# A change to a kernel

A Trainium2 kernel in Tile for eight cores. Each change is traced through the code before it is run; then its result is given, and at the end why.

## The inputs

From the reference program:

~~~python
D_MODEL = 1024
BATCH = 1
SEQ = 1024
DEPTH = 1
ATT_HEADS = 6
ATT_HEAD_DIM = 64
ATT_WIDTH = ATT_HEADS * ATT_HEAD_DIM
IDX_HEADS = 4
IDX_DIM = 64
TOPK_MAX = 256
QBLOCK = 32
POOL_GROUPS = 4
POOL_GROUP_DIM = 64
POOL_WIDTH = POOL_GROUPS * POOL_GROUP_DIM
POOL_WINDOWS = (2, 4, 8, 16)
GLA_HEADS = 4
GLA_DK = 48
GLA_DV = 96
GLA_KEY_WIDTH = GLA_HEADS * GLA_DK
GLA_VAL_WIDTH = GLA_HEADS * GLA_DV
GLA_GATE_RANK = 16
GLA_TAU = 16.0
GLA_CHUNK = 64
MIX_WIDTH = ATT_WIDTH + POOL_WIDTH + GLA_VAL_WIDTH
EPS = 1e-6
IN_SPLITS = (
    ATT_WIDTH, ATT_WIDTH, ATT_WIDTH, ATT_WIDTH,
    IDX_HEADS * IDX_DIM, IDX_DIM, IDX_HEADS,
    POOL_WIDTH, POOL_WIDTH,
    GLA_KEY_WIDTH, GLA_KEY_WIDTH, GLA_VAL_WIDTH,
    GLA_GATE_RANK, GLA_VAL_WIDTH,
)
IN_WIDTH = sum(IN_SPLITS)
kernel_name = "hybrid_dsa_pool_gla_parallel"
_drawn_inputs = setup_float32
def setup_float32(seed: int = 0) -> dict:
    key = jax.random.key(0)
    ks = jax.random.split(key, 12)
    f32 = jnp.float32
    x = jax.random.normal(ks[0], (BATCH, SEQ, D_MODEL), f32)
    norm_g = 1.0 + 0.05 * jax.random.normal(ks[1], (DEPTH, D_MODEL), f32)
    w_in = jax.random.normal(ks[2], (DEPTH, D_MODEL, IN_WIDTH), f32) * D_MODEL ** -0.5
    att_q_gain = 1.0 + 0.05 * jax.random.normal(ks[3], (DEPTH, ATT_HEAD_DIM), f32)
    att_k_gain = 1.0 + 0.05 * jax.random.normal(ks[4], (DEPTH, ATT_HEAD_DIM), f32)
    pool_w = jax.random.normal(ks[5], (DEPTH, POOL_GROUPS, POOL_GROUP_DIM, POOL_GROUP_DIM), f32) * POOL_GROUP_DIM ** -0.5
    pool_scale = 1.0 + 0.1 * jax.random.normal(ks[6], (DEPTH, POOL_WIDTH), f32)
    gla_w_gate = jax.random.normal(ks[7], (DEPTH, GLA_GATE_RANK, GLA_KEY_WIDTH), f32) * GLA_GATE_RANK ** -0.5
    gla_b_gate = 0.1 * jax.random.normal(ks[8], (DEPTH, GLA_KEY_WIDTH), f32)
    gla_out_gain = 1.0 + 0.05 * jax.random.normal(ks[9], (DEPTH, GLA_DV), f32)
    w_out = jax.random.normal(ks[10], (DEPTH, MIX_WIDTH, D_MODEL), f32) * MIX_WIDTH ** -0.5
    return {"x": x, "norm_g": norm_g, "w_in": w_in, "att_q_gain": att_q_gain,
            "att_k_gain": att_k_gain, "pool_w": pool_w, "pool_scale": pool_scale,
            "gla_w_gate": gla_w_gate, "gla_b_gate": gla_b_gate,
            "gla_out_gain": gla_out_gain, "w_out": w_out}
def setup_float32(seed=0):
    import zlib
    import numpy as np
    out = dict(_drawn_inputs(seed))
    spreads = {}
    factors = {'att_q_gain': 8.0,
     'att_k_gain': 8.0,
     'gla_b_gate': 3.658,
     'gla_out_gain': 3.138,
     'pool_scale': 3.318}
    for name, (base, spread) in spreads.items():
        noise = np.random.default_rng([zlib.crc32(name.encode()), seed]).standard_normal(out[name].shape)
        drawn = base * np.exp(spread * noise) if base else spread * noise
        out[name] = __import__('jax').numpy.asarray(drawn.astype(out[name].dtype))
    for name, factor in factors.items():
        out[name] = (out[name] * factor).astype(out[name].dtype)
    return out
def setup_inputs():
    return {k: jnp.asarray(v).astype(jnp.bfloat16) for k, v in setup_float32(0).items()}
~~~

## The kernel

This version passes the check below. Parts that the changes do not touch are left out, as marked.

~~~python
import numpy as np
import concourse.bass as bass
import concourse.tile as tile
from concourse import mybir, masks
from concourse.kernels.custom_comms.operand import DstId, remote_transfer
from concourse.libnrt import (
    TRN2_NUM_CORES_PER_NODE,
    PhysicalAddress,
    get_dma_mask_from_physical,
    logical_to_physical_core_id,
)
DBG = ()
BF = mybir.dt.bfloat16
F32 = mybir.dt.float32
ALU = mybir.AluOpType
ACT = mybir.ActivationFunctionType
AX = mybir.AxisListType
GROUPS = [list(range(8))]
NEG = -1.0e30
NBIS = 11
EPS = 1e-6
WINDOWS = (2, 4, 8, 16)
def input_shard_spec():
    return {"x": (None, ("core_a", "core_b", "hbm"), None)}
def _tables():
    import ml_dtypes
    bf = ml_dtypes.bfloat16
    p = np.arange(128)
    small = np.zeros((8, 128, 91), np.float32)
    band = np.zeros((8, 128, 8, 128), np.float32)
    for c in range(8):
        t = c * 128 + p
        small[c, :, 0] = t
        small[c, :, 1] = np.where(t < 256, -1e29, 3e38)
        below = 1.001 / np.sqrt(np.maximum(t - 254.0, 1.0))
        width = below + 1.001 / 16
        small[c, :, 74] = width / 2 - below
        small[c, :, 75:91] = width[:, None] * 2.0 ** -(np.arange(16) + 1.0)
        for cp in range(8):
            small[c, :, 2 + cp] = 0.0 if cp < c else NEG
            for j in range(8):
                small[c, :, 10 + cp * 8 + j] = 1.0 if cp < j < c else 0.0
        for g, w in enumerate(WINDOWS):
            for tt in range(128):
                cnt = min(c * 128 + tt + 1, w)
                for s in range(tt - w + 1, tt + 1):
                    if s >= 0:
                        band[c, s, g, tt] += 1.0 / cnt
                    elif c > 0:
                        band[c, 128 + s, 4 + g, tt] += 1.0 / cnt
                band[c, tt, g, tt] -= 1.0
    s = p[:, None]
    t = p[None, :]
    mats = np.zeros((128, 4, 128), np.float32)
    mats[:, 0] = ((s <= t).astype(np.float32) - (s <= 63)) / 16
    mats[:, 1] = (s <= t) / 16.0
    mats[:, 2] = -mats[:, 0]
    mats[:, 3] = (s > t) / 16.0
    tri = (s <= t).astype(np.float32)
    return small, band.astype(bf), mats, tri.astype(bf)
def _routes(node_id_4):
    phys = [logical_to_physical_core_id(lg, node_id_4, trn_type="TRN2") for lg in range(TRN2_NUM_CORES_PER_NODE)]
    res = {}
    for lg, ps in enumerate(phys):
        root = phys[lg - lg % 8]
        res[ps] = (lg % 8, root, get_dma_mask_from_physical(ps, root) & 0xFFFF)
    return res
def kernel(tc, ins, outs):
    nc = tc.nc
    V, S, G, T = nc.vector, nc.scalar, nc.gpsimd, nc.tensor
# ... lines 71 to 77 left out
    mats_d = nc.inline_tensor(mats_np, name="matstab")
    tri_d = nc.inline_tensor(tri_np, name="tritab")
    E = mybir.EngineType
    with tc.sbuf_pool(name="sb", bufs=1) as sb, tc.psum_pool(name="ps", bufs=1) as ps, \
            tc.manual_schedule(engines={E.PE, E.Activation, E.DVE, E.SP}):
        def t_(shape, dt, name):
            return sb.tile(shape, dt, name=name)
        def big(dt=F32, shape=(128, 1024)):
            return ps.tile(list(shape), dt, name="bigp", tag="bigp", bufs=3)
        def sml(shape, dt=F32):
            return ps.tile(list(shape), dt, name="smlp", tag="smlp", bufs=2)
        def dbg(name, ap, dt=None):
            if name in DBG:
                d = nc.dram_tensor("dbg_" + name, list(ap.shape), dt or F32)
                nc.sync.dma_start(out=d[:], in_=ap)
# ... lines 93 to 96 left out
        def wtile(n, name):
            return sb.tile([128, 8, n], BF, name=name, tag=name)
        def wload(w, o, c0, n):
            nc.sync.dma_start(out=w[:, :, o:o + n], in_=w_in[:, c0:c0 + n].rearrange("(k p) c -> p k c", p=128))
# ... lines 101 to 108 left out
        w_k = wtile(384, "w_k")
        wload(w_k, 0, 384, 384)
        spid = nc.sync.partition_id()
        small = t_([128, 91], F32, "small")
# ... lines 113 to 117 left out
        for half in range(2):
# ... lines 119 to 126 left out
        ident = t_([128, 128], BF, "ident")
# ... lines 128 to 130 left out
        iota = sb.tile([128, 1024], F32, name="iota", tag="iota")
# ... lines 132 to 134 left out
        half = t_([128, 1], F32, "half")
        V.memset(half[:], 0.5)
        mhalf = t_([128, 8], F32, "mhalf")
# ... lines 138 to 145 left out
        ggr = t_([128, 32], BF, "ggr")
# ... lines 147 to 151 left out
        A = t_([128, 4, 128], BF, "A")
        gst = t_([128, 326], F32, "gst")
        gcf = t_([128, 8], F32, "gcf")
        def warm_pe(n, o=None):
            o = big() if o is None else o
            for _ in range(n):
                T.matmul(o[:, 0:512], zeros[:, 0:128], zeros[:], start=True, stop=True)
        warm_pe(5)
        junk = sb.tile([128, 1024], BF, name="junk", tag="junk")
        ssq = t_([128, 1], F32, "ssq")
        rstd = t_([128, 1], F32, "rstd")
        hr = t_([128, 1], F32, "hr")
        rsc = t_([128, 1], F32, "rsc")
        r64 = t_([128, 1], F32, "r64")
        xh = t_([128, 8, 128], BF, "xh")
# ... lines 167 to 196 left out
        def pj(o, w, c0, n, xs, first, last):
            for k in range(8):
                T.matmul(o, xs[:, k, :], w[:, k, c0:c0 + n], start=(first and k == 0), stop=(last and k == 7))
        def proj(o, w, c0, n):
            pj(o, w, c0, n, xh, True, True)
        def gather(dst, src, pat, stream=None):
            with tc.collective(replica_groups=GROUPS, shared_outs=[dst], sems=1, stream=stream) as cc:
                (recv,) = cc.sems
                inc = cc.remote_dma_broadcast_einops(dst, src, remote_sem=recv, repeat=pat)
                cc.wait_inc(recv, inc, acquire=[dst])
        pik = big(shape=(128, 68))
        piq_ = big()
        ikr = t_([128, 128], BF, "ikr")
        ikT = t_([128, 128], BF, "ikT")
        iw = t_([128, 4], F32, "iw")
        gab = t_([128, 192], F32, "gab")
        gmn = t_([128, 192], F32, "gmn")
        ggT = t_([32, 128], BF, "ggT")
        pj(pik[:], w_idx, 256, 68, xh, True, False)
        pj(piq_[:, 0:256], w_idx, 0, 256, xh, True, False)
        pgg = sml([128, 16])
        proj(pgg[:], w_gg, 0, 16)
        S.activation(ggr[:, 0:16], pgg[:], ACT.Copy, scale=rstd[:])
        pj(pik[:], w_idx, 256, 68, xl, False, True)
        V.tensor_scalar(ikr[:, 0:64], pik[:, 0:64], rstd[:], None, ALU.mult)
        V.scalar_tensor_tensor(ikr[:, 64:128], pik[:, 0:64], rstd[:], ikr[:, 0:64], ALU.mult, ALU.subtract)
        S.copy(iw[:], pik[:, 64:68])
        tpg = sml([32, 128], BF)
        T.transpose(tpg[:], ggr[:], ident[:])
        S.copy(ggT[:], tpg[:])
        for k in range(4):
            T.matmul(piq_[:, 0:256], xl[:, k, :], w_idx[:, k, 0:256], start=False, stop=False)
        tpk = sml([128, 128], BF)
        T.transpose(tpk[:], ikr[:], ident[:])
        V.tensor_copy(ikT[:], tpk[:])
        for k in range(4, 8):
            T.matmul(piq_[:, 0:256], xl[:, k, :], w_idx[:, k, 0:256], start=False, stop=(k == 7))
        pgz = sml([128, 192])
        T.matmul(pgz[:], ggT[0:17, :], wg[:], start=True, stop=True)
        ikall = t_([128, 8, 128], BF, "ikall")
        with tc.high_priority():
            gather(ikall[:], ikT[:], "R p f -> S p R f")
        w_v = wtile(384, "w_v")
        V.tensor_copy(w_v[0:1, 0, 0:1], ikT[0:1, 0:1])
        wload(w_v, 0, 768, 384)
        w_gla = wtile(768, "w_gla")
        wload(w_gla, 0, 2372, 768)
        w_q = wtile(384, "w_q")
        wload(w_q, 0, 0, 384)
        mats = t_([128, 4, 128], F32, "mats")
        nc.sync.dma_start(out=mats[:], in_=mats_d[:])
        triones = t_([128, 1024], BF, "triones")
        G.memset(triones[:, 128:1024], 1.0)
        tri = triones[:, 0:128]
        nc.sync.dma_start(out=tri, in_=tri_d[:])
        w_puz = wtile(512, "w_puz")
        wload(w_puz, 0, 1860, 512)
# ... lines 254 to 256 left out
        for e in range(2):
            nc.sync.dma_start(out=pw[e * 64:e * 64 + 64, :, e * 64:e * 64 + 64],
                              in_=ins["pool_w"][0].rearrange("(j e) c d -> e c j d", e=2)[e])
        mixb = t_([128, 256], BF, "mixb")
        nc.sync.dma_start(out=mixb[:], in_=ins["pool_scale"][0].partition_broadcast(128))
        ogain = t_([128, 96], BF, "ogain")
        nc.sync.dma_start(out=ogain[:], in_=ins["gla_out_gain"][0].partition_broadcast(128))
        iqr = t_([128, 4, 2, 2, 64], BF, "iqr")
        piq = piq_[:, 0:256].rearrange("p (h d) -> p h d", h=4)
        for dup in range(2):
            S.copy(iqr[:, :, 0, dup, :], piq)
        for dup in range(2):
            V.tensor_sub(iqr[:, :, 1, dup, :], piq, iqr[:, :, 0, dup, :])
        S.activation(gab[:], pgz[:], ACT.Abs)
        S.copy(gmn[:], pgz[:])
        G.tensor_scalar(gmn[:], gmn[:], 0.0, None, ALU.min)
        S.activation(gab[:], gab[:], ACT.Exp, scale=-1.0)
        S.activation(gab[:], gab[:], ACT.Ln, bias=1.0)
        G.tensor_tensor(glog[:, :, 0:48], gmn[:].rearrange("p (h d) -> p h d", h=4), gab[:].rearrange("p (h d) -> p h d", h=4), ALU.subtract)
        iqT = t_([128, 8, 128], BF, "iqT")
        pkv = big()
        for k in range(4):
            T.matmul(pkv[:, 0:384], xh[:, k, :], w_k[:, k, :], start=(k == 0), stop=False)
        for q in range(2):
            tpq = sml([128, 4, 128], BF)
            for i in range(4):
                T.transpose(tpq[:, i, :], iqr[:, 2 * q + i // 2, i % 2, :, :].rearrange("p a d -> p (a d)"), ident[:])
            V.tensor_copy(iqT[:, q * 4:q * 4 + 4, :], tpq[:])
        for k in range(4, 8):
            T.matmul(pkv[:, 0:384], xh[:, k, :], w_k[:, k, :], start=False, stop=(k == 7))
        V.tensor_scalar(hr[:], rstd[:], 0.5, None, ALU.mult)
        V.tensor_scalar(rsc[:], rstd[:], 48 ** -0.5, None, ALU.mult)
        V.scalar_tensor_tensor(r64[:], rstd[:], 1.0 / 64, rstd[:], ALU.mult, ALU.mult)
        ksq = t_([128, 6, 64], F32, "ksq")
        S.activation(ksq[:].rearrange("p h d -> p (h d)"), pkv[:, 0:384], ACT.Square)
        cneg = sb.tile([128, 1024], F32, name="cneg", tag="cneg")
        V.tensor_scalar(cneg[:], iota[:], small[:, 0:1], NEG, ALU.is_gt, ALU.mult)
        qkg = t_([128, 1], F32, "qkg")
        V.scalar_tensor_tensor(qkg[:], qg[:], 0.125, kg[:], ALU.mult, ALU.mult)
        km = t_([128, 6], F32, "km")
        V.reduce_sum(km[:], ksq[:], axis=AX.X)
        V.tensor_scalar(km[:], km[:], r64[:], EPS, ALU.mult, ALU.add)
        with tc.high_priority():
            G.tensor_tensor(km[:], km[:], mhalf[:, 0:6], ALU.pow)
        kr = t_([128, 6, 64], BF, "kr")
        score = t_([128, 1024], F32, "score")
        ikflat = ikall[:].rearrange("p r f -> p (r f)")
        sps = {}
        def s_mm(h):
            sps[h] = sp = big()
            for c in range(2):
                for l in range(2):
                    T.matmul(sp[:, c * 512:(c + 1) * 512], iqT[:, 2 * h + l, :], ikflat[:, c * 512:(c + 1) * 512], start=(l == 0), stop=(l == 1))
        rls = {}
        def s_relu(h):
            rls[h] = sb.tile([128, 1024], F32, name="rl", tag="rl", bufs=3)
            S.activation(rls[h][:], sps[h][:], ACT.Relu)
        su = sb.tile([128, 1024], F32, name="su", tag="su")
        def s_acc(h):
            if h == 0:
                V.tensor_scalar(su[:], rls[h][:], iw[:, 0:1], None, ALU.mult)
            else:
                V.scalar_tensor_tensor(su[:], rls[h][:], iw[:, h:h + 1], su[:], ALU.mult, ALU.add)
        s_mm(0)
        s_mm(1)
        s_relu(0)
        s_relu(1)
        s_acc(0)
        s_mm(2)
        s_relu(2)
        s_acc(1)
        s_mm(3)
        s_relu(3)
        s_acc(2)
        for k in range(8):
            T.matmul(pkv[:, 512:896], xh[:, k, :], w_v[:, k, :], start=(k == 0), stop=(k == 7))
        S.activation(warm[:], ones_f[:], ACT.Exp)
        s_acc(3)
        ssc = t_([128, 1], F32, "ssc")
        S.activation(junk[:], su[:], ACT.Square, accum_out=ssc[:])
        sroot = t_([128, 1], F32, "sroot")
        with tc.high_priority():
            G.tensor_tensor(sroot[:], ssc[:], half[:], ALU.pow)
        V.tensor_add(score[:], su[:], cneg[:])
        V.tensor_scalar(km[:], km[:], rstd[:], None, ALU.mult)
        V.tensor_tensor(kr[:], pkv[:, 0:384].rearrange("p (h d) -> p h d", h=6), km[:].unsqueeze(2).to_broadcast([128, 6, 64]), ALU.mult)
        F = {}
        def p_k():
            F["tpk3"] = tpk3 = sml([128, 3, 128], BF)
            for j in range(3):
                T.transpose(tpk3[:, j, :], kr[:, 2 * j:2 * j + 2, :].rearrange("p h d -> p (h d)"), ident[:])
        def f_v():
            S.activation(vview[:, :, 0:64], pkv[:, 512:896].rearrange("p (h d) -> p h d", h=6), ACT.Copy, scale=rstd[:])
        def f_k():
            S.copy(kv[:, 0:384].rearrange("p (j f) -> p j f", j=3), F["tpk3"][:])
            with tc.high_priority():
                gather(KV[:], kv[:], "R p f -> S p R f", "kv")
        KV = t_([128, 8, 774], BF, "KV")
        zz = sb.tile([128, 1024], BF, name="zz", tag="bh", bufs=2)
        sgn = t_([128, 1], F32, "sgn")
        G.tensor_scalar(zz[:], score[:], 0.0, None, ALU.is_equal)
        KT = KV[:, :, 0:384]
        VA = KV[:, :, 384:774]
        dbg("score", score[:])
        gqk = t_([128, 2, 192], F32, "gqk")
        gv = t_([128, 4, 96], BF, "gv")
        def p_g():
            F["pg"] = pg = big()
            warm_pe(4, pg)
            proj(pg[:, 512:896], w_gla, 0, 384)
            proj(pg[:, 0:384], w_gla, 384, 384)
        def f_gq():
            S.activation(gqk[:, 0, :], F["pg"][:, 512:704], ACT.Copy, scale=rsc[:])
            S.activation(gqk[:, 1, :], F["pg"][:, 704:896], ACT.Copy, scale=rstd[:])
        def f_sign():
            S.activation(junk[:], score[:], ACT.Sign, accum_out=sgn[:])
            with tc.high_priority():
                G.tensor_scalar(qb[:], sgn[:], 2.0 ** -101, 256.0 * 2.0 ** -100, ALU.mult, ALU.add)
        def f_gv():
            S.activation(gv[:].rearrange("p h d -> p (h d)"), F["pg"][:, 0:384], ACT.Copy, scale=rstd[:])
        eb = t_([128, 4, 192], F32, "eb")
        def p_mats():
            F["pb"] = pb = big()
            for m in range(4):
                o0 = (m // 2) * 512 + (m % 2) * 192
                T.matmul(pb[:, o0:o0 + 192], mats[:, m, :], glog[:, :, 0:48], start=True, stop=True)
        def f_eb():
            S.activation(eb[:].rearrange("p (b m) f -> p b (m f)", b=2), F["pb"][:].rearrange("p (b f) -> p b f", b=2)[:, :, 0:384], ACT.Exp)
            with tc.high_priority():
                for m in (3, 2, 0, 1):
                    G.tensor_tensor(qk_t[:, m, :, 0:48], gqk[:, m // 2, :].rearrange("p (h d) -> p h d", h=4), eb[:, m, :].rearrange("p (h d) -> p h d", h=4), ALU.mult)
        def p_state():
            F["pS"] = pS = sml([128, 196])
            for h in range(4):
                j, e = h // 2, h % 2
                T.matmul(pS[e * 64:e * 64 + 64, j * 96:j * 96 + 96], qk_t[:, 3, h, :], gv[:, h, :], start=True, stop=True)
            for j in range(2):
                T.matmul(pS[:, 192 + j:193 + j], glog[:, 2 * j:2 * j + 2, :], ones_f[:], start=True, stop=True)
        def f_state():
            pS = F["pS"]
            S.copy(gst[:, 0:192], pS[:, 0:192])
            S.activation(gst[:, 192:194], pS[:, 192:194], ACT.Copy, scale=1.0 / 16)
        GS = t_([128, 8, 326], F32, "GS")
        def f_gsgather():
            with tc.high_priority():
                gather(GS[:], gst[:], "R p f -> S p R f", "gs")
        qkT = t_([128, 1, 2, 128], BF, "qkT")
        def p_qkt():
            F["tpt"] = tpt = sml([128, 6, 128], BF)
            for i in range(3):
                for j in range(2):
                    T.transpose(tpt[:, (4, 0, 2)[i] + j, :], qk_t[:, (2, 0, 1)[i], 2 * j:2 * j + 2, :].rearrange("p h d -> p (h d)"), ident[:])
        def f_qkt():
            tpt = F["tpt"]
            ktv = ktT[:].rearrange("p (j e) f -> p j e f", e=2)
            for e in range(2):
                S.copy(ktv[e * 64:e * 64 + 64, :, e, :], tpt[e * 64:e * 64 + 64, 4:6, :])
        def f_qkt2():
            S.copy(qkT[:, 0], F["tpt"][:, 0:2, :])
            qiv = qiT[:].rearrange("p (j e) f -> p j e f", e=2)
            for e in range(2):
                S.copy(qiv[e * 64:e * 64 + 64, :, e, :], F["tpt"][e * 64:e * 64 + 64, 2:4, :])
        def p_A():
            F["pA"] = pA = sml([128, 4, 128])
            for h in range(4):
                j, e = h // 2, h % 2
                T.matmul(pA[0:64, h, :], ktT[:, h, 0:64], qkT[:, 0, j, :], start=True, stop=True)
                T.matmul(pA[64:128, h, 64:128], ktT[:, h, 64:128], qkT[:, 0, j, 64:128], start=True, stop=True)
        As = sb.tile([128, 4, 128], BF, name="As", tag="junk")
        def f_As():
            S.copy(As[0:64, :, :], F["pA"][0:64, :, :])
            S.copy(As[64:128, :, 64:128], F["pA"][64:128, :, 64:128])
        def f_A():
            G.tensor_tensor(A[0:64, :, :], As[0:64, :, :], tri[0:64, :].unsqueeze(1).to_broadcast([64, 4, 128]), ALU.mult)
            G.tensor_tensor(A[64:128, :, 64:128], As[64:128, :, 64:128], tri[64:128, 64:128].unsqueeze(1).to_broadcast([64, 4, 64]), ALU.mult)
# ... lines 432 to 434 left out
        qr = t_([128, 6, 64], BF, "qr")
        def p_q():
            F["pqu"] = pqu = big()
            proj(pqu[:, 0:384], w_q, 0, 384)
        def p_pu():
            proj(F["pqu"][:, 512:768], w_puz, 0, 256)
        def f_q():
            S.copy(qs[:], F["pqu"][:, 0:384])
            with tc.high_priority():
                G.tensor_tensor(qsq[:].rearrange("p h d -> p (h d)"), qs[:], qs[:], ALU.mult)
        def f_q2():
            V.reduce_sum(qm[:], qsq[:], axis=AX.X)
            with tc.high_priority():
                G.tensor_scalar(qm[:], qm[:], r64[:], EPS, ALU.mult, ALU.add)
                G.tensor_tensor(qm[:], qm[:], mhalf[:, 0:6], ALU.pow)
                G.tensor_scalar(qm[:], qm[:], rstd[:], None, ALU.mult)
                G.tensor_tensor(qr[:], qs[:].rearrange("p (h d) -> p h d", h=6), qm[:].unsqueeze(2).to_broadcast([128, 6, 64]), ALU.mult)
        def p_qT():
            F["tpq3"] = tpq3 = sml([128, 3, 128], BF)
            for j in range(3):
                T.transpose(tpq3[:, j, :], qr[:, 2 * j:2 * j + 2, :].rearrange("p h d -> p (h d)"), ident[:])
        def f_qT():
            tpq3 = F["tpq3"]
            for e in range(2):
                S.activation(qT[e * 64:e * 64 + 64, :, e, :], tpq3[e * 64:e * 64 + 64, :, :], ACT.Copy, scale=qkg[e * 64:e * 64 + 64, :])
        pu = gst[:, 198:326].bitcast(BF)
        def f_pu():
            S.activation(pu, F["pqu"][:, 512:768], ACT.Copy, scale=rstd[:])
        th = sb.tile([128, 1024], F32, name="th", tag="cneg")
        gate = t_([128, 1024], BF, "gate")
        def p_pz():
            F["pgt"] = pgt = big()
            proj(pgt[:, 384:512], w_puz, 256, 128)
            proj(pgt[:, 512:640], w_puz, 384, 128)
        def p_az():
            proj(F["pgt"][:, 0:384], w_z, 0, 384)
        def p_gz():
            proj(F["pgt"][:, 640:1024], w_z, 384, 384)
        zc = sb.tile([128, 1024], F32, name="zc", tag="iota")
        gzo = t_([128, 4, 96], BF, "gzo")
        azg = t_([128, 384], BF, "azg")
        def f_tanh():
            S.activation(th[:], F["pgt"][:], ACT.Tanh, scale=hr[:])
            S.activation(zc[:], F["pgt"][:], ACT.Copy, scale=hr[:])
        def g_pz():
            G.tensor_tensor(th[:, 384:640], th[:, 384:640], zc[:, 384:640], ALU.mult)
            G.tensor_tensor(gate[:, 384:640], th[:, 384:640], zc[:, 384:640], ALU.add)
            G.tensor_tensor(y[:, 384:640], ysc[:, 0:256], gate[:, 384:640], ALU.mult)
        def g_az():
            G.tensor_tensor(th[:, 0:384], th[:, 0:384], zc[:, 0:384], ALU.mult)
            G.tensor_tensor(azg[:], th[:, 0:384], zc[:, 0:384], ALU.add)
        def g_gz():
            G.tensor_tensor(th[:, 640:1024], th[:, 640:1024], zc[:, 640:1024], ALU.mult)
            G.tensor_tensor(gate[:, 640:1024], th[:, 640:1024], zc[:, 640:1024], ALU.add)
            G.tensor_tensor(gzo[:], gate[:, 640:1024].rearrange("p (h d) -> p h d", h=4), ogain[:].unsqueeze(1).to_broadcast([128, 4, 96]), ALU.mult)
        pre = sb.tile([128, 1024], F32, name="pre", tag="rl", bufs=3)
        zT = sb.tile([128, 8, 128], BF, name="zT", tag="pT", bufs=2)
        qb = t_([128, 1], F32, "qb")
        quota = t_([128, 1], F32, "quota")
        score2 = sb.tile([128, 1024], F32, name="score2", tag="su")
        def p_zero():
            F["tpz"] = tpz = sml([128, 8, 128], BF)
            for r in range(8):
                T.transpose(tpz[:, r, :], zz[:, r * 128:(r + 1) * 128], ident[:])
        def f_zero():
            S.copy(zT[:], F["tpz"][:])
        def p_cnt():
            F["cnt"] = cnt = big()
            for r in range(8):
                for c0, c1 in ((r * 128, 512), (max(512, r * 128), 1024)):
                    if c0 < c1:
                        T.matmul(cnt[:, c0:c1], zT[:, r, :], triones[:, c0 - r * 128:c1 - r * 128], start=(r == 0), stop=(r == (3 if c1 == 512 else 7)))
        def f_mix():
            V.tensor_tensor(pw[:].rearrange("p j f -> p (j f)"), pw[:].rearrange("p j f -> p (j f)"), mixb[:], ALU.mult)
        def f_zero2():
            S.activation(quota[:], F["cnt"][:, 1023:1024], ACT.Identity, scale=-(2.0 ** -101), bias=qb[:])
            S.activation(pre[:], F["cnt"][:], ACT.Relu, scale=2.0 ** -100, bias=quota[:])
            with tc.high_priority():
                G.tensor_tensor(score2[:], score[:], pre[:], ALU.subtract)
        y = t_([128, 1024], BF, "y")
        yT = t_([128, 8, 128], BF, "yT")
        hsel = t_([128, 256], BF, "hsel")
# ... lines 517 to 526 left out
        def g_halo():
            G.tensor_copy(hsel[96:128, :], GS[96:128, bass.ds(prev, 1), 198:326].bitcast(BF).rearrange("p a f -> p (a f)"))
        def g_wl():
            for j in range(2):
                G.tensor_tensor(wx[:, j], small[:, 10:74].rearrange("p (a b) -> p b a", a=8),
                                GS[:, :, 192 + j:193 + j].to_broadcast([128, 8, 8]), ALU.mult)
            for n in (4, 2, 1):
                G.tensor_tensor(wx[:, :, 0:n], wx[:, :, 0:n], wx[:, :, n:2 * n], ALU.add)
            G.tensor_tensor(wl[:], wx[:, :, 0], small[:, 2:10].unsqueeze(1).to_broadcast([128, 2, 8]), ALU.add)
        def g_wlexp():
            S.activation(wl[:], wl[:], ACT.Exp)
        def g_carry():
            for j in range(2):
                G.tensor_tensor(gsc[:, :, j, :], GSv[:, 0:7, j, :], wl[:, j, 0:7].unsqueeze(2).to_broadcast([128, 7, 96]), ALU.mult)
        def g_pool():
            pp = sml([128, 2, 128])
            for j in range(2):
                for e in range(2):
                    g = 2 * j + e
                    o_ = pp[e * 64:e * 64 + 64, j, :]
                    T.matmul(o_, pu[:, g * 64:g * 64 + 64], band[:, g, :], start=True, stop=False)
                    T.matmul(o_, hsel[96:128, g * 64:g * 64 + 64], band[96:128, 4 + g, :], start=False, stop=True)
            S.copy(plT[:], pp[:])
        def g_pool2():
            pyb = sml([128, 256])
            for j in range(2):
                T.matmul(pyb[:, j * 128:(j + 1) * 128], plT[:, j, :], pw[:, j, :], start=True, stop=True)
            S.copy(ysc[:, 0:256], pyb[:])
        def g_O(hs):
            if hs[0] == 0:
                F["pO"] = sml([128, 4, 96])
            pO = F["pO"]
            for h in hs:
                j, e = h // 2, h % 2
                T.matmul(pO[:, h, :], A[:, h, :], gv[:, h, :], start=True, stop=False)
                for r in range(7):
                    T.matmul(pO[:, h, :], qiT[:, h, :], gsc[:, r, j, :], start=False, stop=(r == 6))
        def g_O2():
            for h in range(4):
                S.activation(osq[:, h, :], F["pO"][:, h, :], ACT.Square, accum_out=om[:, h:h + 1])
            G.tensor_scalar(om[:], om[:], 1.0 / 96, EPS, ALU.mult, ALU.add)
            G.tensor_tensor(om[:], om[:], mhalf[:, 0:4], ALU.pow)
        def g_O3():
            for h in range(4):
                V.scalar_tensor_tensor(y[:, 640 + h * 96:736 + h * 96], osc[:, h, :], om[:, h:h + 1], gzo[:, h, :], ALU.mult, ALU.mult)
        fill = [[p_k, f_v, p_q], [f_k, f_q, p_zero, p_mats], [f_zero, p_pu], [f_gq, f_gv, f_q2, p_cnt], [f_pu], [f_eb, p_state, p_pz],
                [f_zero2, f_mix, p_qkt, p_qT], [f_state, f_gsgather, p_az], [f_qkt], [f_qkt2, p_A, p_gz], []]
        f_sign()
        p_g()
        cj = sb.tile([128, 1024], BF, name="cj", tag="bh", bufs=2)
        cja = t_([128, 512], BF, "cja")
        steps = t_([128, 16], F32, "steps")
        tbs = t_([128, NBIS + 2], F32, "tbs")
        V.tensor_scalar(tbs[:, 0:1], small[:, 74:75], sroot[:], None, ALU.mult)
        V.tensor_scalar(steps[:], small[:, 75:91], sroot[:], None, ALU.mult)
        c1s = t_([128, NBIS], F32, "c1s")
        a2s = t_([128, NBIS], F32, "a2s")
        ind = t_([128, NBIS], F32, "ind")
        tms = t_([128, NBIS], F32, "tms")
        wo = t_([128, 8, 1024], BF, "wo")
        for i in range(NBIS):
            tb = tbs[:, i:i + 1]
            S.activation(cja[:], score[:, 512:1024], ACT.Sign, scale=-1.0, bias=tb, accum_out=a2s[:, i:i + 1])
            V.tensor_scalar(cj[:, 0:512], score[:, 0:512], tb, None, ALU.is_ge, ALU.add, accum_out=c1s[:, i:i + 1])
            V.tensor_sub(tms[:, i:i + 1], tb, steps[:, i + 1:i + 2])
            V.scalar_tensor_tensor(ind[:, i:i + 1], c1s[:, i:i + 1], 2.0, a2s[:, i:i + 1], ALU.mult, ALU.is_ge)
            V.scalar_tensor_tensor(tbs[:, i + 1:i + 2], ind[:, i:i + 1], steps[:, i:i + 1], tms[:, i:i + 1], ALU.mult, ALU.add)
            for f in fill[i]:
                f()
            if i == 9:
                V.tensor_copy(wo[0:1, 0, 0:1], steps[0:1, 0:1])
                for q in range(2):
                    nc.sync.dma_start(out=wo[:, q * 4:q * 4 + 4, :], in_=w_out[q * 512:q * 512 + 512, :].rearrange("(m p) n -> p m n", p=128))
        tbe = tbs[:, NBIS + 1:NBIS + 2]
        V.scalar_tensor_tensor(tbe, steps[:, NBIS:NBIS + 1], 1.25, tbs[:, NBIS:NBIS + 1], ALU.mult, ALU.add)
        tail = t_([128, 3], F32, "tail")
        f_qT()
        junk2 = sb.tile([128, 1024], BF, name="junk2", tag="bh", bufs=2)
        S.activation(junk2[:], score2[:], ACT.Sign, scale=-1.0, bias=tbe, accum_out=tail[:, 0:1])
        below = sb.tile([128, 1024], F32, name="below", tag="rl", bufs=3)
        V.tensor_scalar(below[:], score2[:], tbe, -3.0e30, ALU.is_ge, ALU.mult)
        V.tensor_add(below[:], below[:], score2[:])
        order = tc.manual_schedule(engines={E.Pool})
        order.__enter__()
        sel8 = t_([128, 8], F32, "sel8")
        G.tensor_scalar(tail[:, 1:2], tail[:, 0:1], 0.5, -257.5, ALU.mult, ALU.add)
        G.tensor_scalar(tail[:, 1:2], tail[:, 1:2], -0.5, 6.5, ALU.max, ALU.min)
        G.tensor_scalar(sel8[:], iota8[:], tail[:, 1:2], -1e38, ALU.is_lt, ALU.mult)
        mx8 = t_([128, 8], F32, "mx8")
        V.max(mx8[:], below[:])
        thr = t_([128, 1], F32, "thr")
        V.tensor_tensor_reduce(out=sel8[:], in0=sel8[:], in1=mx8[:], scale=1.0, scalar=-3.0e38, op0=ALU.add, op1=ALU.max, accum_out=thr[:])
        V.tensor_scalar(thr[:], thr[:], small[:, 1:2], -1e29, ALU.min, ALU.max)
        g_halo()
        g_wl()
# ... lines 622 to 632 left out
        def a_srow(h, w=0):
            j, e = h // 2, h % 2
            srows[h] = srow = big()
            warm_pe(w, srow)
            for c in range(2):
                T.matmul(srow[:, c * 512:(c + 1) * 512], qT[:, j, e, :], KT[:, c * 4:(c + 1) * 4, j * 128:(j + 1) * 128], start=True, stop=True)
        def a_max(h):
            sjs[h] = sj = sb.tile([128, 1024], F32, name="sj", tag="rl", bufs=3)
            V.tensor_tensor_reduce(out=sj[:], in0=srows[h][:], in1=mb[:], scale=-1.0, scalar=3.0e38, op0=ALU.add, op1=ALU.min, accum_out=nmx[:, h:h + 1])
        def a_exp(h):
            ps_[h] = p = sb.tile([128, 1024], BF, name="p", tag="bh", bufs=2)
            S.activation(p[:], sjs[h][:], ACT.Exp, scale=-1.0, bias=nmx[:, h:h + 1])
        def a_tp(h):
            tps[h] = tp = big(BF, (128, 16, 128))
            for r in range(8):
                T.transpose(tp[:, r if r < 5 else r + 3, :], ps_[h][:, r * 128:(r + 1) * 128], ident[:])
        def a_ev(h):
            pTs[h] = pT = sb.tile([128, 8, 128], BF, name="pT", tag="pT", bufs=2)
            V.tensor_copy(pT[:, 0:5, :], tps[h][:, 0:5, :])
            S.copy(pT[:, 5:8, :], tps[h][:, 8:11, :])
        def a_pv(h):
            if h % 2 == 0:
                pos[h // 2] = sml([128, 2, 65])
            for r in range(8):
                T.matmul(pos[h // 2][:, h % 2, :], pTs[h][:, r, :], VA[:, r, h * 65:(h + 1) * 65], start=(r == 0), stop=(r == 7))
        def a_y(j):
            po = pos[j]
            V.reciprocal(rs[:, 2 * j:2 * j + 2], po[:, :, 64])
            for e in range(2):
                h = 2 * j + e
                V.scalar_tensor_tensor(y[:, h * 64:(h + 1) * 64], po[:, e, 0:64], rs[:, h:h + 1], azg[:, h * 64:(h + 1) * 64], ALU.mult, ALU.mult)
        pout = {}
        def o_mm(c, m, last=False):
            T.matmul(pout[c][:], yT[:, m, :], wo[:, m, c * 512:(c + 1) * 512], start=False, stop=last)
        def o_res(c):
            pout[c] = big(shape=(128, 512))
            T.matmul(pout[c][:], ident[:], xrow[:, c * 512:(c + 1) * 512], start=True, stop=False)
# ... lines 670 to 746 left out
        every = sb.tile([128, 8, 1024], BF, name="every", tag="w_gla")
# ... lines 748 to 768 left out
~~~

## The check

Each version is built for the chip and then run in the instruction-level simulator with its race detector on. The run must end, and the outputs must be finite and agree with the reference within bounds. A version can fail by a data race, a semaphore race, a deadlock, NaN or inf, wrong values, a read of memory that it has not written, or a refusal by the build. The simulator fills memory that was never written with NaN and refuses most reads of bytes that still belong to an earlier tile. Tile gives a tile its slot at its first write; tiles of one tag take their slots in the order in which the code first writes them, while other ready work may be reordered; a deadlock over slots is found when the kernel is built.

## Change 1, to the kernel above

~~~diff
--- before.py
+++ after.py
@@ -33,9 +33,9 @@
         small[c, :, 0] = t
         small[c, :, 1] = np.where(t < 256, -1e29, 3e38)
         below = 1.001 / np.sqrt(np.maximum(t - 254.0, 1.0))
-        width = below + 1.001 / 16
-        small[c, :, 74] = width / 2 - below
-        small[c, :, 75:91] = width[:, None] * 2.0 ** -(np.arange(16) + 1.0)
+        small[c, :, 74] = 1.001 / 16 - below
+        small[c, :, 75] = below
+        small[c, :, 76:91] = 2.0 ** -np.arange(15.0)
         for cp in range(8):
             small[c, :, 2 + cp] = 0.0 if cp < c else NEG
             for j in range(8):
@@ -221,13 +221,13 @@
         V.tensor_scalar(ikr[:, 0:64], pik[:, 0:64], rstd[:], None, ALU.mult)
         V.scalar_tensor_tensor(ikr[:, 64:128], pik[:, 0:64], rstd[:], ikr[:, 0:64], ALU.mult, ALU.subtract)
         S.copy(iw[:], pik[:, 64:68])
-        tpg = sml([32, 128], BF)
-        T.transpose(tpg[:], ggr[:], ident[:])
-        S.copy(ggT[:], tpg[:])
         for k in range(4):
             T.matmul(piq_[:, 0:256], xl[:, k, :], w_idx[:, k, 0:256], start=False, stop=False)
         tpk = sml([128, 128], BF)
         T.transpose(tpk[:], ikr[:], ident[:])
+        tpg = sml([32, 128], BF)
+        T.transpose(tpg[:], ggr[:], ident[:])
+        S.copy(ggT[:], tpg[:])
         V.tensor_copy(ikT[:], tpk[:])
         for k in range(4, 8):
             T.matmul(piq_[:, 0:256], xl[:, k, :], w_idx[:, k, 0:256], start=False, stop=(k == 7))
@@ -263,10 +263,10 @@
         nc.sync.dma_start(out=ogain[:], in_=ins["gla_out_gain"][0].partition_broadcast(128))
         iqr = t_([128, 4, 2, 2, 64], BF, "iqr")
         piq = piq_[:, 0:256].rearrange("p (h d) -> p h d", h=4)
-        for dup in range(2):
-            S.copy(iqr[:, :, 0, dup, :], piq)
-        for dup in range(2):
-            V.tensor_sub(iqr[:, :, 1, dup, :], piq, iqr[:, :, 0, dup, :])
+        S.copy(iqr[:, :, 0, 0, :], piq)
+        V.tensor_sub(iqr[:, :, 1, 0, :], piq, iqr[:, :, 0, 0, :])
+        V.tensor_copy(iqr[:, :, 0, 1, :], iqr[:, :, 0, 0, :])
+        V.tensor_copy(iqr[:, :, 1, 1, :], iqr[:, :, 1, 0, :])
         S.activation(gab[:], pgz[:], ACT.Abs)
         S.copy(gmn[:], pgz[:])
         G.tensor_scalar(gmn[:], gmn[:], 0.0, None, ALU.min)
@@ -274,72 +274,67 @@
         S.activation(gab[:], gab[:], ACT.Ln, bias=1.0)
         G.tensor_tensor(glog[:, :, 0:48], gmn[:].rearrange("p (h d) -> p h d", h=4), gab[:].rearrange("p (h d) -> p h d", h=4), ALU.subtract)
         iqT = t_([128, 8, 128], BF, "iqT")
-        pkv = big()
+        pkk = big()
         for k in range(4):
-            T.matmul(pkv[:, 0:384], xh[:, k, :], w_k[:, k, :], start=(k == 0), stop=False)
+            T.matmul(pkk[:, 0:384], xh[:, k, :], w_k[:, k, :], start=(k == 0), stop=False)
         for q in range(2):
             tpq = sml([128, 4, 128], BF)
             for i in range(4):
                 T.transpose(tpq[:, i, :], iqr[:, 2 * q + i // 2, i % 2, :, :].rearrange("p a d -> p (a d)"), ident[:])
             V.tensor_copy(iqT[:, q * 4:q * 4 + 4, :], tpq[:])
-        for k in range(4, 8):
-            T.matmul(pkv[:, 0:384], xh[:, k, :], w_k[:, k, :], start=False, stop=(k == 7))
-        V.tensor_scalar(hr[:], rstd[:], 0.5, None, ALU.mult)
-        V.tensor_scalar(rsc[:], rstd[:], 48 ** -0.5, None, ALU.mult)
-        V.scalar_tensor_tensor(r64[:], rstd[:], 1.0 / 64, rstd[:], ALU.mult, ALU.mult)
-        ksq = t_([128, 6, 64], F32, "ksq")
-        S.activation(ksq[:].rearrange("p h d -> p (h d)"), pkv[:, 0:384], ACT.Square)
         cneg = sb.tile([128, 1024], F32, name="cneg", tag="cneg")
         V.tensor_scalar(cneg[:], iota[:], small[:, 0:1], NEG, ALU.is_gt, ALU.mult)
         qkg = t_([128, 1], F32, "qkg")
         V.scalar_tensor_tensor(qkg[:], qg[:], 0.125, kg[:], ALU.mult, ALU.mult)
-        km = t_([128, 6], F32, "km")
-        V.reduce_sum(km[:], ksq[:], axis=AX.X)
-        V.tensor_scalar(km[:], km[:], r64[:], EPS, ALU.mult, ALU.add)
-        with tc.high_priority():
-            G.tensor_tensor(km[:], km[:], mhalf[:, 0:6], ALU.pow)
         kr = t_([128, 6, 64], BF, "kr")
         score = t_([128, 1024], F32, "score")
         ikflat = ikall[:].rearrange("p r f -> p (r f)")
         sps = {}
+        def ps_half(shape):
+            return big()
         def s_mm(h):
-            sps[h] = sp = big()
             for c in range(2):
+                sps[h, c] = sp = (sml if (h, c) in ((0, 0), (0, 1), (2, 1), (3, 0)) else ps_half)([128, 512])
                 for l in range(2):
-                    T.matmul(sp[:, c * 512:(c + 1) * 512], iqT[:, 2 * h + l, :], ikflat[:, c * 512:(c + 1) * 512], start=(l == 0), stop=(l == 1))
+                    T.matmul(sp[:, 0:512], iqT[:, 2 * h + l, :], ikflat[:, c * 512:(c + 1) * 512], start=(l == 0), stop=(l == 1))
         rls = {}
+        V.tensor_scalar(hr[:], rstd[:], 0.5, None, ALU.mult)
+        V.tensor_scalar(rsc[:], rstd[:], 48 ** -0.5, None, ALU.mult)
+        V.scalar_tensor_tensor(r64[:], rstd[:], 1.0 / 64, rstd[:], ALU.mult, ALU.mult)
         def s_relu(h):
             rls[h] = sb.tile([128, 1024], F32, name="rl", tag="rl", bufs=3)
-            S.activation(rls[h][:], sps[h][:], ACT.Relu)
+            for c in range(2):
+                S.activation(rls[h][:, c * 512:c * 512 + 512], sps[h, c][:, 0:512], ACT.Relu)
         su = sb.tile([128, 1024], F32, name="su", tag="su")
         def s_acc(h):
-            if h == 0:
-                V.tensor_scalar(su[:], rls[h][:], iw[:, 0:1], None, ALU.mult)
-            else:
-                V.scalar_tensor_tensor(su[:], rls[h][:], iw[:, h:h + 1], su[:], ALU.mult, ALU.add)
-        s_mm(0)
-        s_mm(1)
-        s_relu(0)
-        s_relu(1)
-        s_acc(0)
-        s_mm(2)
-        s_relu(2)
-        s_acc(1)
-        s_mm(3)
-        s_relu(3)
-        s_acc(2)
+            for c in (slice(0, 512), slice(512, 1024)) if h < 3 else (slice(0, 1024),):
+                if h == 0:
+                    V.tensor_scalar(su[:, c], rls[h][:, c], iw[:, 0:1], None, ALU.mult)
+                else:
+                    V.scalar_tensor_tensor(su[:, c], rls[h][:, c], iw[:, h:h + 1], su[:, c], ALU.mult, ALU.add)
+        for h in range(4):
+            s_mm(h)
+            s_relu(h)
+            s_acc(h)
+        for k in range(4, 8):
+            T.matmul(pkk[:, 0:384], xh[:, k, :], w_k[:, k, :], start=False, stop=(k == 7))
+        pkv = big()
         for k in range(8):
             T.matmul(pkv[:, 512:896], xh[:, k, :], w_v[:, k, :], start=(k == 0), stop=(k == 7))
         S.activation(warm[:], ones_f[:], ACT.Exp)
-        s_acc(3)
+        ksq = t_([128, 6, 64], F32, "ksq")
+        S.activation(ksq[:].rearrange("p h d -> p (h d)"), pkk[:, 0:384], ACT.Square)
         ssc = t_([128, 1], F32, "ssc")
         S.activation(junk[:], su[:], ACT.Square, accum_out=ssc[:])
         sroot = t_([128, 1], F32, "sroot")
-        with tc.high_priority():
-            G.tensor_tensor(sroot[:], ssc[:], half[:], ALU.pow)
+        porder = tc.manual_schedule(engines={E.Pool})
+        porder.__enter__()
+        G.tensor_tensor(sroot[:], ssc[:], half[:], ALU.pow)
         V.tensor_add(score[:], su[:], cneg[:])
-        V.tensor_scalar(km[:], km[:], rstd[:], None, ALU.mult)
-        V.tensor_tensor(kr[:], pkv[:, 0:384].rearrange("p (h d) -> p h d", h=6), km[:].unsqueeze(2).to_broadcast([128, 6, 64]), ALU.mult)
+        km = t_([128, 6], F32, "km")
+        ks = t_([128, 384], F32, "ks")
+        zz = sb.tile([128, 1024], BF, name="zz", tag="bh", bufs=2)
+        G.tensor_scalar(zz[:], score[:], 0.0, None, ALU.is_equal)
         F = {}
         def p_k():
             F["tpk3"] = tpk3 = sml([128, 3, 128], BF)
@@ -352,9 +347,6 @@
             with tc.high_priority():
                 gather(KV[:], kv[:], "R p f -> S p R f", "kv")
         KV = t_([128, 8, 774], BF, "KV")
-        zz = sb.tile([128, 1024], BF, name="zz", tag="bh", bufs=2)
-        sgn = t_([128, 1], F32, "sgn")
-        G.tensor_scalar(zz[:], score[:], 0.0, None, ALU.is_equal)
         KT = KV[:, :, 0:384]
         VA = KV[:, :, 384:774]
         dbg("score", score[:])
@@ -362,16 +354,16 @@
         gv = t_([128, 4, 96], BF, "gv")
         def p_g():
             F["pg"] = pg = big()
-            warm_pe(4, pg)
             proj(pg[:, 512:896], w_gla, 0, 384)
             proj(pg[:, 0:384], w_gla, 384, 384)
-        def f_gq():
-            S.activation(gqk[:, 0, :], F["pg"][:, 512:704], ACT.Copy, scale=rsc[:])
-            S.activation(gqk[:, 1, :], F["pg"][:, 704:896], ACT.Copy, scale=rstd[:])
-        def f_sign():
-            S.activation(junk[:], score[:], ACT.Sign, accum_out=sgn[:])
-            with tc.high_priority():
-                G.tensor_scalar(qb[:], sgn[:], 2.0 ** -101, 256.0 * 2.0 ** -100, ALU.mult, ALU.add)
+        def f_ks():
+            S.copy(ks[:], pkk[:, 0:384])
+        def f_gq(m):
+            S.activation(gqk[:, m, :], F["pg"][:, 512 + 192 * m:704 + 192 * m], ACT.Copy, scale=(rsc, rstd)[m][:])
+        def f_gq0():
+            f_gq(0)
+        def f_gq1():
+            f_gq(1)
         def f_gv():
             S.activation(gv[:].rearrange("p h d -> p (h d)"), F["pg"][:, 0:384], ACT.Copy, scale=rstd[:])
         eb = t_([128, 4, 192], F32, "eb")
@@ -382,6 +374,7 @@
                 T.matmul(pb[:, o0:o0 + 192], mats[:, m, :], glog[:, :, 0:48], start=True, stop=True)
         def f_eb():
             S.activation(eb[:].rearrange("p (b m) f -> p b (m f)", b=2), F["pb"][:].rearrange("p (b f) -> p b f", b=2)[:, :, 0:384], ACT.Exp)
+        def f_qk():
             with tc.high_priority():
                 for m in (3, 2, 0, 1):
                     G.tensor_tensor(qk_t[:, m, :, 0:48], gqk[:, m // 2, :].rearrange("p (h d) -> p h d", h=4), eb[:, m, :].rearrange("p (h d) -> p h d", h=4), ALU.mult)
@@ -489,7 +482,6 @@
             G.tensor_tensor(gzo[:], gate[:, 640:1024].rearrange("p (h d) -> p h d", h=4), ogain[:].unsqueeze(1).to_broadcast([128, 4, 96]), ALU.mult)
         pre = sb.tile([128, 1024], F32, name="pre", tag="rl", bufs=3)
         zT = sb.tile([128, 8, 128], BF, name="zT", tag="pT", bufs=2)
-        qb = t_([128, 1], F32, "qb")
         quota = t_([128, 1], F32, "quota")
         score2 = sb.tile([128, 1024], F32, name="score2", tag="su")
         def p_zero():
@@ -497,7 +489,9 @@
             for r in range(8):
                 T.transpose(tpz[:, r, :], zz[:, r * 128:(r + 1) * 128], ident[:])
         def f_zero():
-            S.copy(zT[:], F["tpz"][:])
+            S.copy(zT[:, 0:4, :], F["tpz"][:, 0:4, :])
+        def f_zero1():
+            S.copy(zT[:, 4:8, :], F["tpz"][:, 4:8, :])
         def p_cnt():
             F["cnt"] = cnt = big()
             for r in range(8):
@@ -506,11 +500,13 @@
                         T.matmul(cnt[:, c0:c1], zT[:, r, :], triones[:, c0 - r * 128:c1 - r * 128], start=(r == 0), stop=(r == (3 if c1 == 512 else 7)))
         def f_mix():
             V.tensor_tensor(pw[:].rearrange("p j f -> p (j f)"), pw[:].rearrange("p j f -> p (j f)"), mixb[:], ALU.mult)
-        def f_zero2():
-            S.activation(quota[:], F["cnt"][:, 1023:1024], ACT.Identity, scale=-(2.0 ** -101), bias=qb[:])
-            S.activation(pre[:], F["cnt"][:], ACT.Relu, scale=2.0 ** -100, bias=quota[:])
+        def f_zero2(c=0):
+            o = slice(c * 512, c * 512 + 512)
+            S.activation(pre[:, o], F["cnt"][:, o], ACT.Relu, scale=2.0 ** -100, bias=quota[:])
             with tc.high_priority():
-                G.tensor_tensor(score2[:], score[:], pre[:], ALU.subtract)
+                G.tensor_tensor(score2[:, o], score[:, o], pre[:, o], ALU.subtract)
+        def f_zero3():
+            f_zero2(1)
         y = t_([128, 1024], BF, "y")
         yT = t_([128, 8, 128], BF, "yT")
         hsel = t_([128, 256], BF, "hsel")
@@ -569,28 +565,43 @@
         def g_O3():
             for h in range(4):
                 V.scalar_tensor_tensor(y[:, 640 + h * 96:736 + h * 96], osc[:, h, :], om[:, h:h + 1], gzo[:, h, :], ALU.mult, ALU.mult)
-        fill = [[p_k, f_v, p_q], [f_k, f_q, p_zero, p_mats], [f_zero, p_pu], [f_gq, f_gv, f_q2, p_cnt], [f_pu], [f_eb, p_state, p_pz],
-                [f_zero2, f_mix, p_qkt, p_qT], [f_state, f_gsgather, p_az], [f_qkt], [f_qkt2, p_A, p_gz], []]
-        f_sign()
+        fill = [[f_ks, p_zero], [f_v, p_q], [f_eb, p_k], [f_gq1, f_zero], [f_zero1, f_q, p_cnt], [f_gq0, f_qk, f_gv, p_pu, p_state], [f_k, f_q2, f_state, f_mix, p_pz],
+                [f_pu, f_gsgather, p_qkt, p_az], [f_zero2, p_qT], [f_zero3, p_gz], [f_qkt]]
+        p_mats()
         p_g()
         cj = sb.tile([128, 1024], BF, name="cj", tag="bh", bufs=2)
         cja = t_([128, 512], BF, "cja")
         steps = t_([128, 16], F32, "steps")
         tbs = t_([128, NBIS + 2], F32, "tbs")
-        V.tensor_scalar(tbs[:, 0:1], small[:, 74:75], sroot[:], None, ALU.mult)
-        V.tensor_scalar(steps[:], small[:, 75:91], sroot[:], None, ALU.mult)
+        wsel = t_([128, 1], F32, "wsel")
+        tiny = t_([128, 1], F32, "tiny")
+        V.memset(tiny[:], 1e-37)
         c1s = t_([128, NBIS], F32, "c1s")
         a2s = t_([128, NBIS], F32, "a2s")
         ind = t_([128, NBIS], F32, "ind")
         tms = t_([128, NBIS], F32, "tms")
         wo = t_([128, 8, 1024], BF, "wo")
         for i in range(NBIS):
-            tb = tbs[:, i:i + 1]
+            tb = tbs[:, i:i + 1] if i else tiny[:]
             S.activation(cja[:], score[:, 512:1024], ACT.Sign, scale=-1.0, bias=tb, accum_out=a2s[:, i:i + 1])
             V.tensor_scalar(cj[:, 0:512], score[:, 0:512], tb, None, ALU.is_ge, ALU.add, accum_out=c1s[:, i:i + 1])
-            V.tensor_sub(tms[:, i:i + 1], tb, steps[:, i + 1:i + 2])
+            if i:
+                V.tensor_sub(tms[:, i:i + 1], tb, steps[:, i + 1:i + 2])
             V.scalar_tensor_tensor(ind[:, i:i + 1], c1s[:, i:i + 1], 2.0, a2s[:, i:i + 1], ALU.mult, ALU.is_ge)
-            V.scalar_tensor_tensor(tbs[:, i + 1:i + 2], ind[:, i:i + 1], steps[:, i:i + 1], tms[:, i:i + 1], ALU.mult, ALU.add)
+            if i:
+                V.scalar_tensor_tensor(tbs[:, i + 1:i + 2], ind[:, i:i + 1], steps[:, i:i + 1], tms[:, i:i + 1], ALU.mult, ALU.add)
+            else:
+                V.tensor_scalar(wsel[:], ind[:, 0:1], small[:, 74:75], small[:, 75:76], ALU.mult, ALU.add)
+                V.tensor_scalar(steps[:, 0:15], small[:, 76:91], wsel[:], sroot[:], ALU.mult, ALU.mult)
+                V.scalar_tensor_tensor(tbs[:, 1:2], ind[:, 0:1], 0.5, steps[:, 0:1], ALU.subtract, ALU.mult)
+                V.reduce_sum(km[:], ksq[:], axis=AX.X)
+                G.tensor_scalar(km[:], km[:], r64[:], EPS, ALU.mult, ALU.add)
+                G.tensor_tensor(km[:], km[:], mhalf[:, 0:6], ALU.pow)
+                G.tensor_scalar(km[:], km[:], rstd[:], None, ALU.mult)
+                G.tensor_tensor(kr[:], ks[:].rearrange("p (h d) -> p h d", h=6), km[:].unsqueeze(2).to_broadcast([128, 6, 64]), ALU.mult)
+                G.tensor_scalar(quota[:], a2s[:, 0:1], -0.5, c1s[:, 0:1], ALU.mult, ALU.add)
+                G.tensor_scalar(quota[:], quota[:], 2.0 ** -100, None, ALU.mult)
+                porder.__exit__(None, None, None)
             for f in fill[i]:
                 f()
             if i == 9:
@@ -600,6 +611,8 @@
         tbe = tbs[:, NBIS + 1:NBIS + 2]
         V.scalar_tensor_tensor(tbe, steps[:, NBIS:NBIS + 1], 1.25, tbs[:, NBIS:NBIS + 1], ALU.mult, ALU.add)
         tail = t_([128, 3], F32, "tail")
+        f_qkt2()
+        p_A()
         f_qT()
         junk2 = sb.tile([128, 1024], BF, name="junk2", tag="bh", bufs=2)
         S.activation(junk2[:], score2[:], ACT.Sign, scale=-1.0, bias=tbe, accum_out=tail[:, 0:1])
~~~

### Trace

1. The hunks in the diff's order.
 - Table: `small` column 74 becomes `1.001/16 - below`, 75 becomes `below`, 76:91 holds 15 powers of two.
 - `tpg` moves after `tpk` (tag smlp).
 - `iqr`: the duplicates come from SBUF copies on DVE.
 - `pkv` splits into `pkk` and `pkv` (tag bigp). The early `ksq`, `km` block goes, and score matmuls use half tiles from smlp and bigp.
 - `ksq` moves later; `porder` fixes Pool order; `ks` is new; `zz` moves up; `kr` leaves DVE.
 - `sgn`, `qb` and `f_sign` go; `f_ks`, `f_gq0`, `f_gq1` and `f_qk` come.
 - `f_zero` and `f_zero2` are halved; `quota` moves to Pool.
 - `fill` is rewritten, and `p_mats()` goes before `p_g()`.
 - Bisection trip 0 uses `tiny`, `wsel`; `km`, `kr` and `quota` are made inside trip 0.
 - `f_qkt2` and `p_A` follow the loop.

2. Does the `tpg` move upset smlp (two slots)? First writes run pgg, tpk, tpg, pgz. tpg needs pgg freed by the `ggr` activation, which comes earlier. pgz needs tpk or tpg freed, and `V.tensor_copy(ikT[:], tpk[:])`, which frees tpk, also comes earlier. Nothing stalls.

3. `iqr`: the dup-0 high half is written by `S.copy`, the low half by `V.tensor_sub`, and both dup-1 halves are copied from them. All four parts exist before the transposes, with the old values.

4. Score slots. bigp has 3 slots of 4 KiB (6 banks) and smlp 2 slots of one bank, so 8 banks are full. Tile `[128, 512]` F32 is 2048 bytes, one bank. Call the slots A (pik), B (piq_), C (pkk). (0,0) and (0,1) take smlp after the tpq copies. (1,0) and (1,1) take A and B. (2,0) takes A after `s_relu(1)`, (2,1) smlp, (3,0) smlp, (3,1) B. Each `s_relu(h)` is issued before the next trip's matmuls, so the ACT release precedes each reuse. `pkk` stays open in C, where no other group starts. `pkv` then takes A after `s_relu(2)`.

5. bigp after that: `p_mats` puts pb in B after `s_relu(3)`. `pg` needs C, whose last reader is `S.copy(ks[:], pkk[:, 0:384])` in `fill[0]`, issued after `p_g()` in the code. Is that a cycle? PE waits for ACT. ACT must first finish trip 0's Sign, which needs `score` and `tiny`, not `pg`. A forward slot wait of this kind stood in the old code: `tpq3` in `fill[6]` needed `pS`, freed by `f_state` in `fill[7]`. By slots alone the wait can be met. pqu takes A after `f_v` (trip 1), cnt B after `f_eb` (trip 2), pgt C after `f_gq0` and `f_gv` (trip 5).

6. smlp after that: tpz (trip 0), tpk3 (trip 2), pS (trip 5) after `f_zero1` (trip 4), tpt (trip 7) after `f_k` (trip 6), tpq3 (trip 8) after `f_state` (trip 6), pA after `f_qkt` (trip 10) and `f_qkt2`. Every release precedes its reuse.

7. Bisection arithmetic. Trip 0 counts scores at or above 1e-37. Sign sums 512 elements, so a2 = 512 - 2·above, and `2*c1 >= a2` means count >= 256. `wsel` is 1.001/16 or `below`; steps[0] is that width times `sroot`, and tbs[1] is plus or minus half of it. At trip 1, tms = tb - w/4 and ind adds w/2, a proper halving. Trip 10 reads steps[11], within the 15 written. `quota` = c1 - a2/2 = P - 256, scaled by 2^-100. The old form, 256 + (P - N - Z)/2 with P + N + Z = 1024, is also P - 256. The thresholds agree.

8. Operands: `steps` uses two F32 `[128,1]` pointer scalars; the Trainium skill's VectorE page asks that two such scalars share a dtype, and they do. Pool reads `ks`, `km`, `a2s` and `c1s`, all SBUF, so no PSUM operand reaches GpSimd.

9. The new name `ks`: who writes it before its first read? The only write is in `def f_ks(): S.copy(ks[:], pkk[:, 0:384])`, and `f_ks` is called only through `fill = [[f_ks, p_zero], ...`. The read is `G.tensor_tensor(kr[:], ks[:].rearrange(...), km[:]..., ALU.mult)`, in the `else` of `if i:`. Trip 0 by hand: Sign into cja, cj count, ind, then the `else` block: wsel, steps, tbs[1], km sum, km on Pool, **kr reading ks**, quota, `porder.__exit__`. Only after that comes `for f in fill[i]: f()`, whose first call is `f_ks`. The read is therefore traced before the sole write.

10. Could dependency tracking turn this round? Dependencies follow the order in which accesses are traced. With the read first, the edge is a write after a read: `f_ks` must wait for the kr multiply. Nothing gives kr a write to wait on. `ks = t_([128, 384], F32, "ks")` uses its own name with no memset, and a tile gets its slot only at a first write, so at that read the tile has no written bytes, nor even a slot. No other printed line writes `ks`, and the omitted lines in the kernel before this point do not know the name, since the diff introduces it.

11. What follows from that read: whether met when it is traced or in the simulator, it is a read of bytes this kernel has not written. If it ran, NaN would go into `kr`, then `tpk3` and K. A builder that holds the read until `ks` has a slot would instead stand still, because the write waits for the read; that is a less direct account of the same fault.

12. Remaining places. `km` is written by `V.reduce_sum` from `ksq`, whose activation stands before the loop. `zz` reads `score` after `V.tensor_add`. `f_qk` (trip 5) follows `f_gq1` (trip 3), `f_gq0` and `f_eb` (trip 2). `f_pu` precedes `f_gsgather` in trip 7. Pool's fixed order sroot, zz, km, kr, quota waits only on DVE and ACT results issued without need of later Pool work. No second fault appears.

13. Weighing: slots, bisection and quota close. The read of `ks` in trip 0 is certain on every schedule and comes before any output. The forecast is a failure by reading memory that was never written, with a stall at build over the unallocated tile as the lesser possibility.

Verdict before the run: it reads memory that it has not written, or goes out of bounds (chance of passing: 4 in 100).

### Result

The version read memory that it had not written, or went out of bounds.

~~~text
concourse.bass_interp.WorkerFailure: Worker process crashed during simulation: 1 (exit code 1), 2 (exit code 1), 3 (exit code 1), 4 (exit code 1), 5 (exit code 1), 6 (exit code 1), 8 (exit code 1)
Worker 1 raised RuntimeError: Attempt to read data for sbuf tensor ks_415 (id: 75) accessed memory that's uninitialized
(The other workers' errors are in this exception's `raised`, and on stderr.)
~~~

## Trying a fix

Step 9 found this fault: `ks_415` in the message is the tile `ks`, read by the `kr` multiply in trip 0 before `f_ks` from `fill[0]` is traced. The repair has to trace that copy ahead of the multiply; here it goes after the trip's Sign, and only once.

~~~diff
--- before.py
+++ after.py
@@ -566,5 +566,5 @@
             for h in range(4):
                 V.scalar_tensor_tensor(y[:, 640 + h * 96:736 + h * 96], osc[:, h, :], om[:, h:h + 1], gzo[:, h, :], ALU.mult, ALU.mult)
-        fill = [[f_ks, p_zero], [f_v, p_q], [f_eb, p_k], [f_gq1, f_zero], [f_zero1, f_q, p_cnt], [f_gq0, f_qk, f_gv, p_pu, p_state], [f_k, f_q2, f_state, f_mix, p_pz],
+        fill = [[p_zero], [f_v, p_q], [f_eb, p_k], [f_gq1, f_zero], [f_zero1, f_q, p_cnt], [f_gq0, f_qk, f_gv, p_pu, p_state], [f_k, f_q2, f_state, f_mix, p_pz],
                 [f_pu, f_gsgather, p_qkt, p_az], [f_zero2, p_qT], [f_zero3, p_gz], [f_qkt]]
         p_mats()
@@ -595,4 +595,5 @@
                 V.tensor_scalar(steps[:, 0:15], small[:, 76:91], wsel[:], sroot[:], ALU.mult, ALU.mult)
                 V.scalar_tensor_tensor(tbs[:, 1:2], ind[:, 0:1], 0.5, steps[:, 0:1], ALU.subtract, ALU.mult)
+                f_ks()
                 V.reduce_sum(km[:], ksq[:], axis=AX.X)
                 G.tensor_scalar(km[:], km[:], r64[:], EPS, ALU.mult, ALU.add)
~~~

The multiply now has a traced write of all 384 columns of `ks` to wait for. The ACT order stays Sign, then this copy, so `pg` still waits for the slot of `pkk` behind a copy that needs nothing from `pg`. No tile is added. The remaining risk is a second fault that the early stop hid: the forward slot wait, the `porder` block or the new threshold arithmetic, all of which close on the printed lines. Chance of passing: 86 in 100.

The patched version passed the check.

The run confirms that `ks` now has its write before the `kr` read, and that no second fault shows under the check; the patched version was not run on a chip. The patch cures the fault and gives up nothing of the change, since `pg` waited for this copy already. Calling `f_ks()` before the loop would serve as well, with the copy ahead of trip 0's Sign. No hunk was tested alone.

## Why change 1 failed

The deciding rule is Tile's: dependencies are tracked from the access history, in the order in which instructions are traced, so a deferred function counts from its call and not from its `def`. Before the change no copy was needed: `kr` was made on DVE straight from `pkv` in PSUM, after the matmuls that wrote it.

A chip would be harmed (not run): by the code, `kr` would be formed from whatever bytes stood in `ks`, `p_k` transposes `kr`, and `f_k` gathers the resulting K to all cores.

The trace in hindsight. The forecast was right. Step 9 decided it, by running trip 0 in code order; step 10 rightly saw that tracking gives the read nothing to wait for. Its words "nor even a slot" did not mean a stop at the build: the kernel was built, and the simulator met the read of `ks` at an address whose bytes were unwritten.

Step 7's "tms = tb - w/4 and ind adds w/2" holds: with `steps[:, 0:15]` starting at w, trip 1 subtracts steps[2] = w/4 and adds steps[1] = w/2.

The result settles the doubt in steps 11 and 13 over a stall at build: the kernel was built and the simulator stopped at the read. The patched version's pass agrees with steps 5 and 12, which found that the slot wait of `pg` can be met and that no second fault appears.

To carry over. When a change moves a consumer into straight loop code while its producer sits in a deferred list of functions, run that trip in code order and check that the producer is called before the read, because Tile orders accesses as they are traced.
